# A change to a kernel

A Trainium2 kernel in Tile for eight cores. Each change is traced through the code before it is run; then its result is given, and at the end why.

## The inputs

From the reference program:

~~~python
D_MODEL = 2048
BATCH = 1
SEQ = 256
DEPTH = 1
CHUNK = 64
HEAD_DIM = 64
T5_HEADS = 16
A_HEADS = T5_HEADS
A_KV_HEADS = 2
A_WINDOW_CHUNKS = 2
A_WIDTH = A_HEADS * HEAD_DIM
B_HEADS = T5_HEADS
B_WIDTH = B_HEADS * HEAD_DIM
B_LATENT = 256
IDX_HEADS = 8
IDX_DIM = 64
TOPK_MAX = 256
B_QBLOCK = 128
C_HEADS = 16
C_WIDTH = C_HEADS * HEAD_DIM
C_PREV_CHUNKS = 8
C_REL_MAX = 256
C_REL_SIZE = CHUNK + C_REL_MAX
T5_PAST_BUCKETS = 24
T5_FUT_BUCKETS = 8
T5_BUCKETS = T5_PAST_BUCKETS + T5_FUT_BUCKETS
T5_PAST_EXACT = 12
T5_FUT_EXACT = 4
T5_MAX_DIST = 128
RMS_EPS = 1e-6
NEG = -1e30
PROJ_SIZES = (
    A_WIDTH, A_KV_HEADS * HEAD_DIM, A_KV_HEADS * HEAD_DIM, A_WIDTH,
    B_WIDTH, B_LATENT, IDX_HEADS * IDX_DIM, IDX_DIM, IDX_HEADS, B_WIDTH,
    C_WIDTH, C_WIDTH, C_WIDTH, C_WIDTH,
    D_MODEL, D_MODEL, D_MODEL,
)
PROJ_COLS = sum(PROJ_SIZES)
kernel_name = "hybrid_chunk_causal_swa_dsa_chunkattn"
_drawn_inputs = setup_float32
def setup_float32(seed: int = 0) -> dict:
    key = jax.random.key(0)
    ks = jax.random.split(key, 14)
    f32 = jnp.float32
    nrm = lambda k, shape, scale: jax.random.normal(k, shape, f32) * scale
    return {
        "x": nrm(ks[0], (BATCH, SEQ, D_MODEL), 1.0),
        "ln_g": 1.0 + nrm(ks[1], (DEPTH, D_MODEL), 0.02),
        "w_in": nrm(ks[2], (DEPTH, D_MODEL, PROJ_COLS), D_MODEL ** -0.5),
        "ckv_g": 1.0 + nrm(ks[3], (DEPTH, B_LATENT), 0.02),
        "w_uk": nrm(ks[4], (DEPTH, B_HEADS, HEAD_DIM, B_LATENT), B_LATENT ** -0.5),
        "w_uv": nrm(ks[5], (DEPTH, B_HEADS, B_LATENT, HEAD_DIM), B_LATENT ** -0.5),
        "sink": nrm(ks[6], (DEPTH, A_HEADS), 0.5),
        "c_rel_bias": nrm(ks[7], (DEPTH, C_HEADS, C_REL_SIZE), 0.2),
        "t5_bias": nrm(ks[8], (T5_HEADS, T5_BUCKETS), 0.2),
        "w_pa": nrm(ks[9], (DEPTH, A_WIDTH, D_MODEL), A_WIDTH ** -0.5),
        "w_pb": nrm(ks[10], (DEPTH, B_WIDTH, D_MODEL), B_WIDTH ** -0.5),
        "w_pc": nrm(ks[11], (DEPTH, C_WIDTH, D_MODEL), C_WIDTH ** -0.5),
        "w_o": nrm(ks[12], (DEPTH, D_MODEL, D_MODEL), D_MODEL ** -0.5),
        "final_g": 1.0 + nrm(ks[13], (D_MODEL,), 0.02),
    }
def setup_float32(seed=0):
    import zlib
    import numpy as np
    out = dict(_drawn_inputs(seed))
    spreads = {}
    factors = {'ln_g': 5.729,
     'ckv_g': 8.0,
     'sink': 8.0,
     'c_rel_bias': 6.318,
     't5_bias': 4.189,
     'final_g': 2.779}
    for name, (base, spread) in spreads.items():
        noise = np.random.default_rng([zlib.crc32(name.encode()), seed]).standard_normal(out[name].shape)
        drawn = base * np.exp(spread * noise) if base else spread * noise
        out[name] = __import__('jax').numpy.asarray(drawn.astype(out[name].dtype))
    for name, factor in factors.items():
        out[name] = (out[name] * factor).astype(out[name].dtype)
    return out
def setup_inputs():
    return {k: jnp.asarray(v).astype(jnp.bfloat16) for k, v in setup_float32(0).items()}
~~~

## The kernel

This version passes the check below.

~~~python
import contextlib
import math
import numpy as np
import concourse.bass as bass
from concourse import mybir
BF = mybir.dt.bfloat16
F16 = mybir.dt.float16
F32 = mybir.dt.float32
ALU = mybir.AluOpType
ACT = mybir.ActivationFunctionType
AX = mybir.AxisListType
NEG = -1.0e30
TAKEN = -3.0e38
VL = 384
def input_shard_spec():
    return {}
def _bucket(rel):
    def log_bucket(d, n, exact, max_dist):
        d = np.maximum(d, 0)
        df = np.maximum(d, 1).astype(np.float32)
        large = exact + (
            np.log(df / np.float32(exact)) / np.float32(math.log(max_dist / exact)) * np.float32(n - exact)
        ).astype(np.int32)
        return np.where(d < exact, d, np.minimum(large, n - 1))
    past = log_bucket(-rel, 24, 12, 128)
    fut = 24 + log_bucket(rel - 1, 8, 4, 64)
    return np.where(rel > 0, fut, past)
def _consts():
    bf = mybir.dt.np(BF)
    p = np.arange(128)
    oh = np.zeros((32, VL), np.float32)
    oh[_bucket(127 - np.arange(VL)), np.arange(VL)] = 1.0
    cb = np.concatenate([np.eye(128), np.eye(128)[::-1]], 1).astype(bf)
    selq = ((p[:, None] % 32) == np.arange(32)[None, :]).astype(np.float32)
    mask8 = np.zeros((128, 2, 8), np.float32)
    for q in range(128):
        for e in range(2):
            mask8[q, e, 2 * (q // 32) + e] = 1.0
    c48 = np.concatenate([selq, mask8.reshape(128, 16)], 1).astype(np.float32)
    adm = np.where(np.arange(256)[None, :] // 64 <= np.arange(4)[:, None], 0.0, NEG).astype(np.float32)
    return cb, oh.astype(bf), c48, adm
def kernel(tc, ins, outs):
    with contextlib.ExitStack() as es:
        _body(tc, ins, outs, es)
def _body(tc, ins, outs, es):
    nc = tc.nc
    pid = nc.sync.partition_id()
    pid_act = nc.scalar.partition_id()
    pid_v = nc.vector.partition_id()
    cb_np, oh_np, c48_np, adm_np = _consts()
    cb_d = nc.inline_tensor(cb_np, name="c_bf")
    oh_d = nc.inline_tensor(oh_np, name="c_oh")
    c48_d = nc.inline_tensor(c48_np, name="c_f32")
    adm_d = nc.inline_tensor(adm_np, name="c_adm")
    x_d = ins["x"][0]
    w_d = ins["w_in"][0].rearrange("(k p) c -> p k c", p=128)
    sb = es.enter_context(tc.sbuf_pool(name="sb", bufs=1))
    wk = es.enter_context(tc.sbuf_pool(name="wk", bufs=2))
    dr = es.enter_context(tc.tile_pool(name="dr", bufs=1, space=bass.MemoryType.DRAM))
    pp = es.enter_context(tc.tile_pool(name="pp", bufs=3, space=bass.MemoryType.PSUM))
    pt = es.enter_context(tc.tile_pool(name="pt", bufs=2, space=bass.MemoryType.PSUM))
    ps = es.enter_context(tc.tile_pool(name="ps", bufs=2, space=bass.MemoryType.PSUM))
    po = es.enter_context(tc.tile_pool(name="po", bufs=1, space=bass.MemoryType.PSUM))
    sh_mine = sb.tile([128, 256], F32, name="sh_mine")
    sh_all = sb.tile([128, 8, 256], F32, name="sh_all")
    mk_mine = sb.tile([32, 256], BF, name="mk_mine")
    mk_all = sb.tile([32, 8, 256], BF, name="mk_all")
    y_mine = {m: sb.tile([128, 256], F16, name="y_mine" + m) for m in "ac"}
    y_all = {m: sb.tile([128, 8, 256], F16, name="y_all" + m) for m in "ac"}
    yb_mine = [sb.tile([128, 128], F16, name=f"yb_mine{t}") for t in range(2)]
    yb_all = [sb.tile([128, 8, 128], F16, name=f"yb_all{t}") for t in range(2)]
    m_mine = [sb.tile([128, 2, 128], F16, name=f"m_mine{t}") for t in range(2)]
    m_all = [sb.tile([128, 8, 2, 128], F16, name=f"m_all{t}") for t in range(2)]
    z_mine = [sb.tile([128, 129], F32, name=f"z_mine{t}") for t in range(2)]
    z_all = [sb.tile([128, 8, 129], F32, name=f"z_all{t}") for t in range(2)]
    shared = [sh_all, mk_all, y_all["a"], y_all["c"], *yb_all, *m_all, *z_all]
    cc = es.enter_context(
        tc.collective(replica_groups=[list(range(8))], shared_outs=[t[:] for t in shared], sems=10)
    )
    es.enter_context(
        tc.manual_schedule(
            engines={mybir.EngineType.SP, mybir.EngineType.Pool}
        )
    )
    incs = {}
    def send(i, dst, src, pattern="R p f -> S p R f"):
        incs[i] = cc.remote_dma_broadcast_einops(dst, src, remote_sem=cc.sems[i], repeat=pattern)
    def recv(i, dst):
        cc.wait_inc(cc.sems[i], incs[i], acquire=[dst])
    chain = []
    gates_ = []
    def weights(out, in_, lag=3):
        d = nc.sync.dma_start(out=out, in_=in_)
        if gates_:
            tc.add_manual_dep(
                d.ins,
                gates_.pop().ins.name,
                mybir.DependencyInfo(mybir.DependencyClass.Sync, mybir.DependencyReason.DATA),
                reason="exchange first",
            )
        if len(chain) >= lag:
            tc.add_manual_dep(
                d.ins,
                chain[-lag].ins.name,
                mybir.DependencyInfo(mybir.DependencyClass.Sync, mybir.DependencyReason.DATA),
                reason="weights in flight",
            )
        chain.append(d)
    def load_w(name, off, cols, tag=None):
        t = sb.tile([128, 16, cols], BF, name=name, tag=tag or name)
        for c in range(2):
            weights(t[:, c * 8 : c * 8 + 8, :], w_d[:, c * 8 : c * 8 + 8, bass.ds(off, cols)])
        return t
    rows = sb.tile([20, 128], BF, name="rows")
    cb = sb.tile([128, 256], BF, name="cb")
    oh = sb.tile([32, VL], BF, name="oh")
    nc.vector.memset(rows[:], 0.0)
    nc.scalar.dma_start(out=cb[:], in_=cb_d[:, :])
    nc.scalar.dma_start(out=rows[0:16, :], in_=ins["ln_g"][0].rearrange("(k p) -> k p", p=128))
    nc.scalar.dma_start(out=rows[16:18, :], in_=ins["ckv_g"][0].rearrange("(k p) -> k p", p=128))
    nc.scalar.dma_start(out=rows[18:20, 0:32], in_=ins["t5_bias"][bass.ds(pid_act * 2, 2), :])
    nc.scalar.dma_start(out=oh[:], in_=oh_d[:, :])
    identb = cb[:, 0:128]
    flipb = cb[:, 128:256]
    xt = sb.tile([128, 2, 2048], BF, name="xt", tag="s_xt")
    for c in range(4):
        nc.sync.dma_start(
            out=xt[:, :, c * 512 : (c + 1) * 512],
            in_=x_d[:, c * 512 : (c + 1) * 512].rearrange("(b p) f -> p b f", p=128),
        )
    wsh = sb.tile([128, 16, 128], BF, name="wsh", tag="s_a")
    shoff = pid * 128 - (pid // 7) * 3200 + 3328
    for c in range(2):
        nc.sync.dma_start(out=wsh[:, c * 8 : c * 8 + 8, :], in_=w_d[:, c * 8 : c * 8 + 8, bass.ds(shoff, 128)])
    mhalf = sb.tile([128, 2], F32, name="mhalf")
    nc.gpsimd.memset(mhalf[:], -0.5)
    bC = sb.tile([128, 2, 256], BF, name="bC")
    bT = sb.tile([128, 2, 256], BF, name="bT")
    bA = sb.tile([128, 2, 256], BF, name="bA")
    nc.gpsimd.memset(bC[0:64, :, 0:64], NEG)
    ones32 = sb.tile([128, 128], F32, name="ones32")
    nc.gpsimd.memset(ones32[:], 1.0)
    q_t = {}
    for m in "cab":
        q_t[m] = sb.tile([128, 2, 256], F16, name="q" + m)
        nc.gpsimd.memset(q_t[m][64:128, 0, :], 0.0)
        nc.gpsimd.memset(q_t[m][0:64, 1, :], 0.0)
    v_t = {}
    for m in "cab":
        v_t[m] = sb.tile([128, 2, 2, 128], F16, name="v" + m)
        nc.gpsimd.memset(v_t[m][:], 0.0)
    iqz = sb.tile([128, 2, 4, 32], F32, name="iqz")
    nc.gpsimd.memset(iqz[:], 0.0)
    xT = sb.tile([128, 16, 256], BF, name="xT", tag="s_xT")
    hT = sb.tile([128, 16, 256], F16, name="hT")
    for c in range(4):
        tr = pt.tile([128, 4, 256], BF, tag="pt")
        for kk in range(4):
            for b in range(2):
                k = c * 4 + kk
                nc.tensor.transpose(tr[:, kk, b * 128 : (b + 1) * 128], xt[:, b, k * 128 : (k + 1) * 128], identb)
        if c < 2:
            nc.vector.tensor_copy(xT[:, c * 4 : c * 4 + 4, :], tr[:])
        else:
            nc.scalar.copy(xT[:, c * 4 : c * 4 + 4, :], tr[:])
    gT = sb.tile([128, 20], F32, name="gT")
    tr = pt.tile([128, 20], BF, tag="pt")
    nc.tensor.transpose(tr[:], rows[:], identb[0:20, 0:20])
    nc.vector.tensor_copy(gT[:], tr[:])
    t5T = sb.tile([32, 2], BF, name="t5T")
    nc.vector.tensor_copy(t5T[:], gT[0:32, 18:20])
    acc = pp.tile([2, VL], F32, tag="pp")
    nc.tensor.matmul(acc[:], t5T[:], oh[:], start=True, stop=True)
    vrow = sb.tile([2, VL], BF, name="vrow")
    nc.scalar.copy(vrow[:], acc[:])
    scr = dr.tile([2, VL], BF, name="scr")
    nc.scalar.dma_start(out=scr[:, :], in_=vrow[:])
    for k in range(11, 16):
        nc.gpsimd.tensor_scalar(hT[:, k, :], xT[:, k, :], gT[:, k : k + 1], None, op0=ALU.mult)
    whi = sb.tile([128, 16, 128], F16, name="whi", tag="s_b")
    wlo = sb.tile([128, 16, 128], BF, name="wlo", tag="s_c")
    for k in range(8):
        nc.vector.tensor_scalar(whi[:, k, :], wsh[:, k, :], gT[:, k : k + 1], None, op0=ALU.mult)
    for k in range(8, 16):
        nc.scalar.activation(whi[:, k, :], wsh[:, k, :], ACT.Copy, scale=gT[:, k : k + 1])
    for k in range(16):
        nc.vector.scalar_tensor_tensor(
            wlo[:, k, :], wsh[:, k, :], gT[:, k : k + 1], whi[:, k, :], op0=ALU.mult, op1=ALU.subtract
        )
    acc = pp.tile([128, 256], F32, tag="pp")
    for k in range(16):
        nc.tensor.matmul(acc[:], whi[:, k, :], xT[:, k, :], start=(k == 0), stop=False)
    for k in range(16):
        nc.tensor.matmul(acc[:], wlo[:, k, :], xT[:, k, :], start=False, stop=(k == 15))
    with tc.high_priority():
        sh_done = nc.vector.tensor_copy(sh_mine[:], acc[:])
    send(0, sh_all[:], sh_mine[:])
    ssx = sb.tile([128, 2], F32, name="ssx")
    junk = sb.tile([128, 2048], BF, name="junk", tag="s_wo")
    for b in range(2):
        nc.scalar.activation(junk[:], xt[:, b, :], ACT.Square, accum_out=ssx[:, b : b + 1])
    nc.vector.tensor_scalar(ssx[:], ssx[:], 1.0 / 2048, 1e-6, op0=ALU.mult, op1=ALU.add)
    rx = sb.tile([128, 2], F32, name="rx")
    nc.gpsimd.tensor_tensor(rx[:], ssx[:], mhalf[:], ALU.pow)
    c48 = sb.tile([128, 48], F32, name="c48")
    nc.sync.dma_start(out=c48[:], in_=c48_d[:, :])
    selq = c48[:, 0:32]
    mask8 = c48[:, 32:48].rearrange("p (e h) -> p e h", e=2)
    adm = sb.tile([32, 256], F32, name="adm")
    nc.sync.dma_start(out=adm[:], in_=adm_d[bass.ds(pid // 2, 1), :].broadcast_to([32, 256]))
    sink = sb.tile([128, 2], BF, name="sink")
    nc.sync.dma_start(out=sink[:], in_=ins["sink"][0:1, bass.ds(pid * 2, 2)].broadcast_to([128, 2]))
    w_kc = load_w("w_kc", pid * 128 + 6216, 128)
    w_g = {}
    w_g["a"] = load_w("w_ga", pid * 256 + 9288, 256)
    cr = ins["c_rel_bias"][0, bass.ds(pid * 2, 2), 0:256]
    for p0, w in ((64, 256), (0, 192)):
        nc.sync.dma_start(
            out=bC[p0 : p0 + 64, :, 256 - w : 256],
            in_=bass.AP(cr.tensor, cr.offset, [[1, 64], [320, 2], [1, w]], runtime_checks=cr.runtime_checks),
        )
    wuk = sb.tile([128, 256], BF, name="wuk")
    nc.sync.dma_start(out=wuk[:], in_=ins["w_uk"][0, bass.ds(pid * 2, 2)].rearrange("h d c -> (h d) c"))
    wuv = sb.tile([128, 2, 2, 64], BF, name="wuv")
    for h in range(2):
        nc.sync.dma_start(
            out=wuv[:, :, h, :],
            in_=ins["w_uv"][0, bass.ds(pid * 2 + h, 1)].rearrange("o (k p) d -> p (o k) d", p=128),
        )
    nc.sync.dma_start(
        out=bT[:], in_=bass.AP(scr[:, :].tensor, scr[:, :].offset, [[1, 128], [VL, 2], [1, 256]])
    )
    gates_.append(sh_done)
    w_g["c"] = load_w("w_gc", pid * 256 + 13384, 256)
    w_qc = load_w("w_qc", pid * 128 + 5192, 128)
    w_vc = load_w("w_vc", pid * 128 + 7240, 128)
    w_zc = load_w("w_zc", pid * 128 + 8264, 128)
    w_va = load_w("w_va", (pid // 4) * 64 + 1152, 64)
    w_qa = load_w("w_qa", pid * 128, 128)
    w_qb = load_w("w_qb", pid * 128 + 2304, 128, "s_b")
    w_za = load_w("w_za", pid * 128 + 1280, 128, "s_a")
    w_zb = load_w("w_zb", pid * 128 + 4168, 128, "s_c")
    w_g["b"] = load_w("w_gb", pid * 256 + 11336, 256, "s_xT")
    w_p = {}
    for m in "cab":
        w_p[m] = sb.tile([128, 8, 256], BF, name="w_p" + m)
        weights(w_p[m][:], ins["w_p" + m][0, :, bass.ds(pid * 256, 256)].rearrange("(k p) c -> p k c", p=128))
    fg = sb.tile([128, 256], BF, name="fg")
    nc.sync.dma_start(
        out=fg[:], in_=ins["final_g"][bass.ds(pid * 256, 256)].unsqueeze(0).broadcast_to([128, 256])
    )
    xown = sb.tile([128, 2, 256], BF, name="xown")
    nc.sync.dma_start(out=xown[:], in_=x_d[:, bass.ds(pid * 256, 256)].rearrange("(b p) f -> p b f", p=128))
    w_o = sb.tile([128, 16, 256], BF, name="w_o", tag="s_wo")
    for c in range(2):
        weights(
            w_o[:, c * 8 : c * 8 + 8, :],
            ins["w_o"][0, c * 1024 : (c + 1) * 1024, bass.ds(pid * 256, 256)].rearrange("(k p) c -> p k c", p=128),
        )
    for k in range(11):
        nc.vector.tensor_scalar(hT[:, k, :], xT[:, k, :], gT[:, k : k + 1], None, op0=ALU.mult)
    ident32 = sb.tile([128, 128], F32, name="ident32")
    nc.vector.tensor_copy(ident32[:], identb)
    def bcast(col, name):
        acc = pp.tile([128, 256], F32, tag="pp")
        for b in range(2):
            dg = wk.tile([128, 128], F32, tag="dg")
            nc.vector.tensor_scalar(dg[:], ident32[:], col[:, b : b + 1], None, op0=ALU.mult)
            nc.tensor.matmul(acc[:, b * 128 : (b + 1) * 128], ones32[:], dg[:], start=True, stop=True)
        t = sb.tile([128, 256], F32, name=name)
        nc.scalar.copy(t[:], acc[:])
        return t
    def proj_T(w, c0=0):
        acc = pp.tile([128, 256], F32, tag="pp")
        for k in range(16):
            nc.tensor.matmul(acc[:], w[:, k, c0 : c0 + 128], hT[:, k, :], start=(k == 0), stop=(k == 15))
        return acc
    def q_tile(m, w):
        acc = proj_T(w)
        for h in range(2):
            r = slice(64 * h, 64 * h + 64)
            nc.vector.tensor_tensor(q_t[m][r, h, :], acc[r, :], rxb8[r, :], ALU.mult)
    sz = {}
    def silu2(m, w):
        acc = proj_T(w)
        u = wk.tile([128, 256], F32, tag="u")
        nc.vector.tensor_tensor(u[:], acc[:], rxb[:], ALU.mult)
        t = wk.tile([128, 256], F32, tag="t")
        nc.scalar.activation(t[:], u[:], ACT.Tanh, scale=0.5)
        s = sb.tile([128, 256], F32, name="sz" + m)
        nc.vector.scalar_tensor_tensor(s[:], t[:], 1.0, u[:], op0=ALU.add, op1=ALU.mult)
        sz[m] = s
    tg = {}
    def gate(m, ct):
        acc = proj_T(w_g[m], ct * 128)
        u = wk.tile([128, 256], F32, tag="u")
        nc.vector.tensor_tensor(u[:], acc[:], rxb[:], ALU.mult)
        t = sb.tile([128, 256], F32, name=f"tg{m}{ct}")
        nc.scalar.activation(t[:], u[:], ACT.Tanh, scale=0.5)
        tg[m, ct] = t
    def v_proj(m, w, b):
        n = w.shape[-1]
        acc = pp.tile([128, n], F32, tag="pp")
        for k in range(16):
            nc.tensor.matmul(acc[:], hT[:, k, b * 128 : (b + 1) * 128], w[:, k, :], start=(k == 0), stop=(k == 15))
        for h in range(2):
            c = slice(64 * h, 64 * h + 64)
            s = c if n == 128 else slice(0, 64)
            nc.scalar.activation(v_t[m][:, b, h, c], acc[:, s], ACT.Copy, scale=rx[:, b : b + 1])
    def attention(m, kT, bias, mask, use_sink, write):
        q, v = q_t[m], v_t[m]
        p = [None, None]
        pT = [None, None]
        def scores(b):
            w = 128 * (b + 1)
            s = ps.tile([128, 2, 256], F32, tag="ps")
            for h in range(2):
                nc.tensor.matmul(s[:, h, 0:w], q[:, h, b * 128 : (b + 1) * 128], kT[:, 0:w], start=True, stop=False)
                if mask:
                    nc.tensor.matmul(s[:, h, 0:w], identb, mk[:, b, 0:w], start=False, stop=False)
                for kb in range(b + 1):
                    nc.tensor.matmul(
                        s[:, h, kb * 128 : (kb + 1) * 128],
                        bias[:, h, (b - kb) * 128 : (b - kb + 1) * 128],
                        flipb,
                        start=False,
                        stop=(kb == b),
                    )
            st = wk.tile([128, 4, 2], F32, tag="st", bufs=4)
            nc.vector.reduce_max(st[:, 0, :], s[:, :, 0:w], AX.X, negate=True)
            if use_sink:
                nc.vector.tensor_tensor(st[:, 0, :], st[:, 0, :], nsink[:], ALU.min)
                nc.vector.tensor_tensor(st[:, 2, :], st[:, 0, :], nsink[:], ALU.subtract)
            p[b] = wk.tile([128, 2, 256], F16, name="p", tag="p", bufs=4)
            for h in range(2):
                nc.scalar.activation(
                    p[b][:, h, 0:w], s[:, h, 0:w], ACT.Exp, bias=st[:, 0, h : h + 1], accum_out=st[:, 1, h : h + 1]
                )
            if use_sink:
                nc.scalar.activation(st[:, 2, :], st[:, 2, :], ACT.Exp)
            return st
        def normalise(b, st):
            w = 128 * (b + 1)
            if use_sink:
                nc.vector.tensor_tensor(st[:, 1, :], st[:, 1, :], st[:, 2, :], ALU.add)
            nc.vector.reciprocal(st[:, 3, :], st[:, 1, :])
            for h in range(2):
                nc.vector.tensor_scalar(
                    p[b][:, h, 0:w], p[b][:, h, 0:w], st[:, 3, h : h + 1], None, op0=ALU.mult
                )
        def transposes(b):
            tr = pt.tile([128, 2, 2, 128], F16, tag="pt")
            for h in range(2):
                for kb in range(b + 1):
                    nc.tensor.transpose(tr[:, h, kb, :], p[b][:, h, kb * 128 : (kb + 1) * 128], ident16[:])
            pT[b] = wk.tile([128, 2, 2, 128], F16, name="pT", tag="pT")
            nc.vector.tensor_copy(pT[b][:, :, 0 : b + 1, :], tr[:, :, 0 : b + 1, :])
        def values(b):
            o = po.tile([128, 128], F32, tag="po")
            n = 0
            for h in range(2):
                for kb in range(b + 1):
                    nc.tensor.matmul(
                        o[:], v[:, kb, h, :], pT[b][:, h, kb, :], start=(n == 0), stop=(n == 2 * (b + 1) - 1)
                    )
                    n += 1
            write(b, o)
        with tc.high_priority():
            st0 = scores(0)
            st1 = scores(1)
            normalise(0, st0)
            normalise(1, st1)
        yield
        yield
        with tc.high_priority():
            transposes(0)
            transposes(1)
        yield
        with tc.high_priority():
            values(0)
            values(1)
        yield
    def write_y(m):
        def write(b, o):
            c = slice(b * 128, b * 128 + 128)
            nc.vector.scalar_tensor_tensor(y_mine[m][:, c], o[:], 0.5, sz[m][:, c], op0=ALU.mult, op1=ALU.mult)
        return write
    def write_yb(b, o):
        c = slice(b * 128, b * 128 + 128)
        nc.vector.scalar_tensor_tensor(yb_mine[b][:], o[:], 0.5, sz["b"][:, c], op0=ALU.mult, op1=ALU.mult)
        send(4 + b, yb_all[b][:], yb_mine[b][:])
    sc = sb.tile([32, 256], F32, name="sc")
    def indexer():
        with tc.high_priority():
            iw4 = sb.tile([128, 4, 32], F32, name="iw4")
            own = bass.ds(pid_v * 32, 32)
            nc.vector.tensor_copy(iqz[0:64, 0], sh_all[0:64, 2:6, own])
            nc.vector.tensor_copy(iqz[64:128, 1], sh_all[64:128, 2:6, own])
            nc.vector.tensor_copy(iw4[:], sh_all[:, 6:7, own].broadcast_to([128, 4, 32]))
            ik2 = sb.tile([128, 256], F32, name="ik2")
            acc = pp.tile([128, 256], F32, tag="pp")
            nc.tensor.matmul(acc[:], selik[:], sh_all[:, 6, :], start=True, stop=True)
            nc.vector.tensor_tensor(ik2[:], acc[:], rxb[:], ALU.mult)
            iwp = pp.tile([128, 8], F32, tag="pp")
            nc.tensor.matmul(
                iwp[:], iw4[:].rearrange("p j q -> p (j q)"), ident32[:, 64:72], start=True, stop=True
            )
            iwm = sb.tile([128, 2, 8], F32, name="iwm")
            for e in range(2):
                nc.vector.tensor_tensor(iwm[:, e, :], iwp[:], mask8[:, e, :], ALU.mult)
            iwc = sb.tile([128, 2], F32, name="iwc")
            nc.vector.reduce_sum(iwc[:], iwm[:], AX.X)
        yield
        with tc.high_priority():
            sidx = ps.tile([128, 2, 256], F32, tag="ps")
            rel = sb.tile([128, 2, 256], F32, name="rel")
            for e in range(2):
                nc.tensor.matmul(
                    sidx[:, e, :], iqz[:, e].rearrange("p j q -> p (j q)"), ik2[:], start=True, stop=True
                )
                nc.vector.tensor_scalar(
                    rel[:, e, :], sidx[:, e, :], 0.0, iwc[:, e : e + 1], op0=ALU.max, op1=ALU.mult
                )
        yield
        with tc.high_priority():
            scp = pp.tile([32, 256], F32, tag="pp")
            for e in range(2):
                nc.tensor.matmul(scp[:], selq, rel[:, e, :], start=(e == 0), stop=(e == 1))
            nc.vector.tensor_tensor(sc[:], scp[:], adm[:], ALU.add)
        yield
        with tc.high_priority():
            for i in range(8):
                m8 = wk.tile([32, 8], F32, tag="m8")
                nc.vector.max(m8[:], sc[:])
                nc.vector.match_replace(sc[:], m8[:], sc[:], TAKEN)
            nc.vector.tensor_scalar(mk_mine[:], sc[:], -2.0e38, NEG, op0=ALU.is_ge, op1=ALU.mult)
            send(1, mk_all[:], mk_mine[:])
        yield
    kc = sb.tile([128, 256], F16, name="kc")
    acc_kc = proj_T(w_kc)
    rxb = bcast(rx, "rxb")
    rxb8 = sb.tile([128, 256], F32, name="rxb8")
    nc.vector.tensor_scalar(rxb8[:], rxb[:], 0.125, None, op0=ALU.mult)
    nc.vector.tensor_tensor(kc[:], acc_kc[:], rxb[:], ALU.mult)
    ident16 = sb.tile([128, 128], F16, name="ident16")
    nc.vector.tensor_copy(ident16[:], identb)
    selik = sb.tile([128, 2, 64], F32, name="selik")
    nc.vector.tensor_copy(selik[:], ident32[:, 0:64].unsqueeze(1).broadcast_to([128, 2, 64]))
    selik = selik[:].rearrange("p a b -> p (a b)")
    selka = sb.tile([128, 2, 64], F16, name="selka")
    kvg = bass.ds((pid_v // 4) * 64, 64)
    for e in range(2):
        nc.vector.tensor_copy(selka[:, e, :], ident16[:, kvg])
    nc.vector.memset(bA[64:128, :, 128:256], NEG)
    nc.vector.tensor_copy(bA[:, :, 0:128], bT[:, :, 0:128])
    nc.vector.tensor_copy(bA[0:64, :, 128:192], bT[0:64, :, 128:192])
    nc.vector.memset(bA[0:64, :, 0:64], NEG)
    nc.vector.memset(bA[0:64, :, 192:256], NEG)
    gate("a", 0)
    gate("a", 1)
    recv(0, sh_all[:])
    idx = indexer()
    next(idx, None)
    gate("c", 0)
    next(idx, None)
    ckg = sb.tile([128, 2, 256], F16, name="ckg")
    csq = sb.tile([128, 2, 256], F32, name="csq")
    nc.scalar.activation(csq[:], sh_all[:, 0:2, :], ACT.Square)
    gate("c", 1)
    next(idx, None)
    ssp = pp.tile([128, 2], F32, tag="pp")
    for b in range(2):
        for s in range(2):
            nc.tensor.matmul(
                ssp[:, b : b + 1],
                csq[:, s, b * 128 : (b + 1) * 128],
                ones32[:, 0:1],
                start=(s == 0),
                stop=(s == 1),
            )
    rc = sb.tile([128, 2], F32, name="rc")
    rr = sb.tile([128, 2], F32, name="rr")
    nc.vector.tensor_tensor(rr[:], rx[:], rx[:], ALU.mult)
    nc.vector.tensor_tensor(rc[:], ssp[:], rr[:], ALU.mult)
    nc.vector.tensor_scalar(rc[:], rc[:], 1.0 / 256, 1e-6, op0=ALU.mult, op1=ALU.add)
    nc.gpsimd.tensor_tensor(rc[:], rc[:], mhalf[:], ALU.pow)
    nc.gpsimd.tensor_tensor(rc[:], rc[:], rx[:], ALU.mult)
    next(idx, None)
    q_tile("c", w_qc)
    next(idx, None)
    v_proj("c", w_vc, 0)
    next(idx, None)
    v_proj("c", w_vc, 1)
    att_c = attention("c", kc, bC, False, False, write_y("c"))
    next(att_c)
    next(idx, None)
    for s in range(2):
        nc.vector.tensor_scalar(ckg[:, s, :], sh_all[:, s, :], gT[:, 16 + s : 17 + s], None, op0=ALU.mult)
    rcb = bcast(rc, "rcb")
    next(idx, None)
    silu2("c", w_zc)
    next(att_c)
    next(idx, None)
    v_proj("a", w_va, 0)
    v_proj("a", w_va, 1)
    next(att_c)
    next(idx, None)
    wukT = sb.tile([128, 2, 128], BF, name="wukT")
    tr = pt.tile([128, 2, 128], BF, tag="pt")
    for s in range(2):
        nc.tensor.transpose(tr[:, s, :], wuk[:, s * 128 : (s + 1) * 128], identb)
    nc.scalar.copy(wukT[:], tr[:])
    q_tile("a", w_qa)
    next(idx, None)
    next(att_c)
    send(2, y_all["c"][:], y_mine["c"][:])
    next(idx, None)
    nsink = sb.tile([128, 2], F32, name="nsink")
    nc.vector.tensor_scalar(nsink[:], sink[:], -1.0, None, op0=ALU.mult)
    ka16 = sb.tile([128, 256], F16, name="ka16")
    nc.vector.tensor_tensor(ka16[:], sh_all[:, 7, :], rxb[:], ALU.mult)
    next(idx, None)
    ka = sb.tile([128, 256], F16, name="ka")
    kb_ = sb.tile([128, 256], F16, name="kb_")
    acc = pp.tile([128, 256], F32, tag="pp")
    for s in range(2):
        nc.tensor.matmul(acc[:], wukT[:, s, :], ckg[:, s, :], start=(s == 0), stop=(s == 1))
    nc.vector.tensor_tensor(kb_[:], acc[:], rcb[:], ALU.mult)
    acc = pp.tile([128, 256], F32, tag="pp")
    nc.tensor.matmul(acc[:], selka[:].rearrange("p a b -> p (a b)"), ka16[:], start=True, stop=True)
    nc.scalar.copy(ka[:], acc[:])
    for b in range(2):
        acc = pp.tile([128, 128], F32, tag="pp")
        for s in range(2):
            nc.tensor.matmul(
                acc[:],
                ckg[:, s, b * 128 : (b + 1) * 128],
                wuv[:, s].rearrange("p h d -> p (h d)"),
                start=(s == 0),
                stop=(s == 1),
            )
        for h in range(2):
            c = slice(64 * h, 64 * h + 64)
            nc.scalar.activation(v_t["b"][:, b, h, c], acc[:, c], ACT.Copy, scale=rc[:, b : b + 1])
    q_tile("b", w_qb)
    for _ in idx:
        pass
    att_a = attention("a", ka, bA, False, True, write_y("a"))
    next(att_a)
    recv(1, mk_all[:])
    mk = sb.tile([128, 2, 256], BF, name="mk")
    for r in range(4):
        nc.vector.tensor_copy(mk[32 * r : 32 * r + 32], mk_all[:, r::4, :])
    silu2("a", w_za)
    next(att_a)
    att_b = attention("b", kb_, bT, True, False, write_yb)
    next(att_b)
    next(att_a)
    silu2("b", w_zb)
    next(att_b)
    next(att_a)
    send(3, y_all["a"][:], y_mine["a"][:])
    gate("b", 0)
    next(att_b)
    gate("b", 1)
    next(att_b)
    recv(2, y_all["c"][:])
    recv(3, y_all["a"][:])
    mac = sb.tile([128, 2, 256], F32, name="mac")
    def p_half(m, t):
        c = slice(t * 128, t * 128 + 128)
        for ct in range(2):
            acc = pp.tile([128, 128], F32, tag="pp")
            for r in range(8):
                y = yb_all[t][:, r, :] if m == "b" else y_all[m][:, r, c]
                nc.tensor.matmul(
                    acc[:], w_p[m][:, r, ct * 128 : (ct + 1) * 128], y, start=(r == 0), stop=(r == 7)
                )
            if m == "c":
                nc.vector.scalar_tensor_tensor(
                    mac[:, ct, c], tg[m, ct][:, c], 1.0, acc[:], op0=ALU.add, op1=ALU.mult
                )
                continue
            pr = wk.tile([128, 128], F32, tag="pr")
            nc.vector.scalar_tensor_tensor(pr[:], tg[m, ct][:, c], 1.0, acc[:], op0=ALU.add, op1=ALU.mult)
            nc.vector.tensor_tensor(
                m_mine[t][:, ct, :] if m == "b" else mac[:, ct, c], pr[:], mac[:, ct, c], ALU.add
            )
    for t in range(2):
        p_half("c", t)
        p_half("a", t)
        recv(4 + t, yb_all[t][:])
        p_half("b", t)
        send(6 + t, m_all[t][:], m_mine[t][:], "R p c f -> S p R c f")
    def wo_half(t):
        acc = pp.tile([128, 256], F32, tag="pp")
        for k in range(16):
            nc.tensor.matmul(
                acc[:], m_all[t][:, k // 2, k % 2, :], w_o[:, k, :], start=(k == 0), stop=(k == 15)
            )
        zf = wk.tile([128, 256], F32, tag="zf")
        nc.vector.scalar_tensor_tensor(zf[:], acc[:], 0.5, xown[:, t, :], op0=ALU.mult, op1=ALU.add)
        junk = wk.tile([128, 256], BF, tag="junk2")
        nc.scalar.activation(junk[:], zf[:], ACT.Square, accum_out=z_mine[t][:, 128:129])
        nc.vector.tensor_tensor(z_mine[t][:, 0:128].bitcast(F16), zf[:], fg[:], ALU.mult)
        send(8 + t, z_all[t][:], z_mine[t][:])
    obs = sb.tile([128, 2, 8, 256], BF, name="obs", tag="s_xt")
    def final_half(t):
        ob = obs[:, t]
        sso = sb.tile([128, 1], F32, name=f"sso{t}")
        nc.vector.reduce_sum(sso[:], z_all[t][:, :, 128:129].rearrange("p r o -> p (r o)"), AX.X)
        nc.vector.tensor_scalar(sso[:], sso[:], 1.0 / 2048, 1e-6, op0=ALU.mult, op1=ALU.add)
        nc.gpsimd.tensor_tensor(sso[:], sso[:], mhalf[:, 0:1], ALU.pow)
        nc.vector.tensor_scalar(ob, z_all[t][:, :, 0:128].bitcast(F16), sso[:], None, op0=ALU.mult)
        nc.sync.dma_start(
            out=outs[0][0, t * 128 : (t + 1) * 128, :], in_=ob.rearrange("p r f -> p (r f)")
        )
    recv(6, m_all[0][:])
    wo_half(0)
    recv(7, m_all[1][:])
    wo_half(1)
    recv(8, z_all[0][:])
    final_half(0)
    recv(9, z_all[1][:])
    final_half(1)
~~~

## The check

Each version is built for the chip and then run in the instruction-level simulator with its race detector on. The run must end, and the outputs must be finite and agree with the reference within bounds. A version can fail by a data race, a semaphore race, a deadlock, NaN or inf, wrong values, a read of memory that it has not written, or a refusal by the build. The simulator fills memory that was never written with NaN and refuses most reads of bytes that still belong to an earlier tile. Tile gives a tile its slot at its first write; tiles of one tag take their slots in the order in which the code first writes them, while other ready work may be reordered; a deadlock over slots is found when the kernel is built.

## Change 1, to the kernel above

~~~diff
--- before.py
+++ after.py
@@ -123,16 +123,16 @@
     identb = cb[:, 0:128]
     flipb = cb[:, 128:256]
     xt = sb.tile([128, 2, 2048], BF, name="xt", tag="s_xt")
-    for c in range(4):
+    for c in range(2):
         nc.sync.dma_start(
-            out=xt[:, :, c * 512 : (c + 1) * 512],
-            in_=x_d[:, c * 512 : (c + 1) * 512].rearrange("(b p) f -> p b f", p=128),
+            out=xt[:, :, c * 1024 : (c + 1) * 1024],
+            in_=x_d[:, c * 1024 : (c + 1) * 1024].rearrange("(b p) f -> p b f", p=128),
         )
     wsh = sb.tile([128, 16, 128], BF, name="wsh", tag="s_a")
     shoff = pid * 128 - (pid // 7) * 3200 + 3328
     for c in range(2):
         nc.sync.dma_start(out=wsh[:, c * 8 : c * 8 + 8, :], in_=w_d[:, c * 8 : c * 8 + 8, bass.ds(shoff, 128)])
-    mhalf = sb.tile([128, 2], F32, name="mhalf")
+    mhalf = sb.tile([128, 256], F32, name="mhalf")
     nc.gpsimd.memset(mhalf[:], -0.5)
     bC = sb.tile([128, 2, 256], BF, name="bC")
     bT = sb.tile([128, 2, 256], BF, name="bT")
@@ -140,6 +140,8 @@
     nc.gpsimd.memset(bC[0:64, :, 0:64], NEG)
     ones32 = sb.tile([128, 128], F32, name="ones32")
     nc.gpsimd.memset(ones32[:], 1.0)
+    onesb = sb.tile([128, 128], BF, name="onesb")
+    nc.gpsimd.memset(onesb[:], 1.0)
     q_t = {}
     for m in "cab":
         q_t[m] = sb.tile([128, 2, 256], F16, name="q" + m)
@@ -179,14 +181,16 @@
         nc.gpsimd.tensor_scalar(hT[:, k, :], xT[:, k, :], gT[:, k : k + 1], None, op0=ALU.mult)
     whi = sb.tile([128, 16, 128], F16, name="whi", tag="s_b")
     wlo = sb.tile([128, 16, 128], BF, name="wlo", tag="s_c")
-    for k in range(8):
-        nc.vector.tensor_scalar(whi[:, k, :], wsh[:, k, :], gT[:, k : k + 1], None, op0=ALU.mult)
-    for k in range(8, 16):
-        nc.scalar.activation(whi[:, k, :], wsh[:, k, :], ACT.Copy, scale=gT[:, k : k + 1])
-    for k in range(16):
-        nc.vector.scalar_tensor_tensor(
-            wlo[:, k, :], wsh[:, k, :], gT[:, k : k + 1], whi[:, k, :], op0=ALU.mult, op1=ALU.subtract
-        )
+    wpr = sb.tile([128, 16, 128], F32, name="wpr", tag="s_gw")
+    for c in range(2):
+        k = slice(8 * c, 8 * c + 8)
+        nc.vector.tensor_tensor(
+            wpr[:, k, :], wsh[:, k, :], gT[:, k].unsqueeze(2).broadcast_to([128, 8, 128]), ALU.mult
+        )
+        nc.scalar.copy(whi[:, k, :], wpr[:, k, :])
+    for c in range(2):
+        k = slice(8 * c, 8 * c + 8)
+        nc.vector.tensor_tensor(wlo[:, k, :], wpr[:, k, :], whi[:, k, :], ALU.subtract)
     acc = pp.tile([128, 256], F32, tag="pp")
     for k in range(16):
         nc.tensor.matmul(acc[:], whi[:, k, :], xT[:, k, :], start=(k == 0), stop=False)
@@ -201,7 +205,7 @@
         nc.scalar.activation(junk[:], xt[:, b, :], ACT.Square, accum_out=ssx[:, b : b + 1])
     nc.vector.tensor_scalar(ssx[:], ssx[:], 1.0 / 2048, 1e-6, op0=ALU.mult, op1=ALU.add)
     rx = sb.tile([128, 2], F32, name="rx")
-    nc.gpsimd.tensor_tensor(rx[:], ssx[:], mhalf[:], ALU.pow)
+    nc.gpsimd.tensor_tensor(rx[:], ssx[:], mhalf[:, 0:2], ALU.pow)
     c48 = sb.tile([128, 48], F32, name="c48")
     nc.sync.dma_start(out=c48[:], in_=c48_d[:, :])
     selq = c48[:, 0:32]
@@ -240,7 +244,7 @@
     w_qb = load_w("w_qb", pid * 128 + 2304, 128, "s_b")
     w_za = load_w("w_za", pid * 128 + 1280, 128, "s_a")
     w_zb = load_w("w_zb", pid * 128 + 4168, 128, "s_c")
-    w_g["b"] = load_w("w_gb", pid * 256 + 11336, 256, "s_xT")
+    w_g["b"] = load_w("w_gb", pid * 256 + 11336, 256, "s_gw")
     w_p = {}
     for m in "cab":
         w_p[m] = sb.tile([128, 8, 256], BF, name="w_p" + m)
@@ -270,10 +274,11 @@
         t = sb.tile([128, 256], F32, name=name)
         nc.scalar.copy(t[:], acc[:])
         return t
+    korder = [*range(11, 16), *range(11)]
     def proj_T(w, c0=0):
         acc = pp.tile([128, 256], F32, tag="pp")
-        for k in range(16):
-            nc.tensor.matmul(acc[:], w[:, k, c0 : c0 + 128], hT[:, k, :], start=(k == 0), stop=(k == 15))
+        for n, k in enumerate(korder):
+            nc.tensor.matmul(acc[:], w[:, k, c0 : c0 + 128], hT[:, k, :], start=(n == 0), stop=(n == 15))
         return acc
     def q_tile(m, w):
         acc = proj_T(w)
@@ -463,28 +468,25 @@
     next(idx, None)
     gate("c", 0)
     next(idx, None)
+    ckn = sb.tile([128, 2, 256], F32, name="ckn")
+    csq = sb.tile([128, 2, 256], BF, name="csq")
+    rcb = sb.tile([128, 256], F32, name="rcb")
     ckg = sb.tile([128, 2, 256], F16, name="ckg")
-    csq = sb.tile([128, 2, 256], F32, name="csq")
-    nc.scalar.activation(csq[:], sh_all[:, 0:2, :], ACT.Square)
+    nc.vector.tensor_tensor(
+        ckn[:], sh_all[:, 0:2, :], rxb[:].unsqueeze(1).broadcast_to([128, 2, 256]), ALU.mult
+    )
+    nc.scalar.activation(csq[:], ckn[:], ACT.Square)
     gate("c", 1)
     next(idx, None)
-    ssp = pp.tile([128, 2], F32, tag="pp")
-    for b in range(2):
-        for s in range(2):
-            nc.tensor.matmul(
-                ssp[:, b : b + 1],
-                csq[:, s, b * 128 : (b + 1) * 128],
-                ones32[:, 0:1],
-                start=(s == 0),
-                stop=(s == 1),
-            )
-    rc = sb.tile([128, 2], F32, name="rc")
-    rr = sb.tile([128, 2], F32, name="rr")
-    nc.vector.tensor_tensor(rr[:], rx[:], rx[:], ALU.mult)
-    nc.vector.tensor_tensor(rc[:], ssp[:], rr[:], ALU.mult)
-    nc.vector.tensor_scalar(rc[:], rc[:], 1.0 / 256, 1e-6, op0=ALU.mult, op1=ALU.add)
-    nc.gpsimd.tensor_tensor(rc[:], rc[:], mhalf[:], ALU.pow)
-    nc.gpsimd.tensor_tensor(rc[:], rc[:], rx[:], ALU.mult)
+    ssp = pp.tile([128, 256], F32, tag="pp")
+    for s in range(2):
+        nc.tensor.matmul(ssp[:], onesb[:], csq[:, s, :], start=(s == 0), stop=(s == 1))
+    nc.vector.tensor_scalar(rcb[:], ssp[:], 1.0 / 256, 1e-6, op0=ALU.mult, op1=ALU.add)
+    nc.gpsimd.tensor_tensor(rcb[:], rcb[:], mhalf[:], ALU.pow)
+    for s in range(2):
+        nc.vector.scalar_tensor_tensor(
+            ckg[:, s, :], ckn[:, s, :], gT[:, 16 + s : 17 + s], rcb[:], op0=ALU.mult, op1=ALU.mult
+        )
     next(idx, None)
     q_tile("c", w_qc)
     next(idx, None)
@@ -494,9 +496,6 @@
     att_c = attention("c", kc, bC, False, False, write_y("c"))
     next(att_c)
     next(idx, None)
-    for s in range(2):
-        nc.vector.tensor_scalar(ckg[:, s, :], sh_all[:, s, :], gT[:, 16 + s : 17 + s], None, op0=ALU.mult)
-    rcb = bcast(rc, "rcb")
     next(idx, None)
     silu2("c", w_zc)
     next(att_c)
@@ -525,7 +524,7 @@
     acc = pp.tile([128, 256], F32, tag="pp")
     for s in range(2):
         nc.tensor.matmul(acc[:], wukT[:, s, :], ckg[:, s, :], start=(s == 0), stop=(s == 1))
-    nc.vector.tensor_tensor(kb_[:], acc[:], rcb[:], ALU.mult)
+    nc.scalar.copy(kb_[:], acc[:])
     acc = pp.tile([128, 256], F32, tag="pp")
     nc.tensor.matmul(acc[:], selka[:].rearrange("p a b -> p (a b)"), ka16[:], start=True, stop=True)
     nc.scalar.copy(ka[:], acc[:])
@@ -541,7 +540,7 @@
             )
         for h in range(2):
             c = slice(64 * h, 64 * h + 64)
-            nc.scalar.activation(v_t["b"][:, b, h, c], acc[:, c], ACT.Copy, scale=rc[:, b : b + 1])
+            nc.scalar.copy(v_t["b"][:, b, h, c], acc[:, c])
     q_tile("b", w_qb)
     for _ in idx:
         pass
~~~

### Trace

1. The hunks, in order.
   - `xt` is loaded by 2 DMAs of 1024 columns instead of 4 of 512.
   - `mhalf` grows from [128, 2] to [128, 256] F32.
   - `onesb` [128, 128] BF is new, filled on Pool.
   - `whi`/`wlo` are built from a new `wpr` [128, 16, 128] F32, tag `s_gw`.
   - The `rx` pow reads `mhalf[:, 0:2]`.
   - `w_gb` moves from tag `s_xT` to `s_gw`.
   - `proj_T` walks k in `korder`.
   - The latent norm is rewritten: `ckn`, BF `csq`, `ssp` [128, 256], `rcb` from a Pool pow, and an already normalised `ckg`. `rc` and `rr` go, with the late `ckg` loop and `bcast(rc, "rcb")`.
   - `kb_` and `v_t["b"]` become plain ScalarE copies.

2. `xt` loads. Trip c=0 covers columns 0..1023 and trip c=1 covers 1024..2047, on both sides. All 2048 columns of both row blocks are written before the transposes read them. The bytes are the same as before.

3. `wpr`. Trip c=0 has k = 0:8. `gT[:, k].unsqueeze(2).broadcast_to([128, 8, 128])` goes [128, 8], then [128, 8, 1], then step 0 over 128, so element (p, k, j) is multiplied by gT[p, k]. That is the old per-k scalar. Trip c=1 takes 8:16; gT columns 0..15 hold `ln_g`. Both inputs are in SBUF and start at partition 0, so the Trainium skill's VectorE warning about two SBUF inputs starting in different quadrants does not apply. `nc.scalar.copy(whi[:, k, :], wpr[:, k, :])` rounds to F16, and `wlo` = `wpr` - `whi` in fp32 then BF. That is the same split as the fused form gave.

4. Slot tag `s_gw`. The first owner is `wpr` (16*128*4 = 8192 B), the second is `w_gb` (16*256*2 = 8192 B). Can the SP queue, kept in program order, block on this? The `w_gb` DMA needs the readers of `wpr` done: two scalar copies and two subtracts. Those need `wsh` and `gT`, whose DMAs are issued earlier and which wait on nothing later on SP. `w_za` on `s_a` needs `wsh` free, now read only by the two multiplies. `w_qb` and `w_zb` need the `whi` and `wlo` matmuls done, as they did. No cycle forms.

5. `korder` is [11..15, 0..10], 16 distinct values. n=0 gives k=11 with start=True, n=5 gives k=0, and n=15 gives k=10 with stop=True. All of `hT` is written: 11..15 by Pool, 0..10 by VectorE. Only the first matmul starts the group, so the other fifteen add to it.

6. Latent norm order. `ckn` reads `sh_all[:, 0:2, :]` after `recv(0, sh_all[:])`, and `rxb`, which `bcast(rx, "rxb")` writes earlier. `csq` is the square of `ckn`. `onesb` is all ones, so each of the 128 rows of `ssp` holds the sum over partitions for its token, accumulated over s=0,1. The output is 256 fp32 = 1 KiB, inside one bank. `rcb` = ssp/256 + 1e-6 goes to SBUF by VectorE, so the Pool pow touches no PSUM. `mhalf` is [128, 256], matching `rcb`.

7. Is the value unchanged? The old scale was rx * (ss*rx²/256 + eps)^-0.5 on raw `sh_all`. The new one folds rx into `ckn` and the power into `rcb`, with g from `gT[:, 16+s]`. `kb_` therefore needs no `rcb`, and V needs no per-token `rc`, since the columns of `ckg` are already scaled by token. BF rounding of `csq` is under 2^-8 per term and averages over 256 terms. F16 holds the normalised values: with `ckv_g` near 8 they are some tens. No remaining line reads `rc` or `rr`. `final_half` uses `mhalf[:, 0:1]`, still valid.

8. Pool order: the `onesb` memset, the `hT` rows, send 0, the `rx` pow, receive 0, one `rcb` pow, then send 1. If the communication calls sit on Pool, does the new pow hold up anything it needs? It needs `ssp`, hence `sh_all`, which receive 0 already provides. Slots of `pp` are taken in code order; `ssp` is freed by one VectorE op, with no later tile in its inputs. The number of `next(idx, None)` calls does not change.

9. Space in `sb`, bytes per partition.
   - Exchange tiles: sh 9216, mk 4608, y 9216, yb 4608, m 9216, z 1032+8256; sum 46152.
   - `rows`, `cb`, `oh` 1536; `s_xt` 8192; `s_a`, `s_b`, `s_c` 12288; three biases 3072; `ones32` 512; q and v 6144; `iqz` 1024; `s_xT` 8192; `hT` 8192; running 95304.
   - `gT`, `t5T`, `vrow` 852; `s_wo` 8192; `ssx`, `rx`, `c48`, `adm`, `sink` 1236; `w_kc`, `w_ga` 12288; `wuk`, `wuv` 1024; `w_gc`, `w_qc`, `w_vc`, `w_zc`, `w_va`, `w_qa` 26624; `w_p` 12288; `fg`, `xown` 1536; running 159344.
   - `ident32`, `rxb`, `rcb` 2560; sz 3072; tg 6144; indexer 4680; `kc`, `rxb8`, `ident16`, `selik`, `selka` 2560; `ckg` 1024; `wukT`, `nsink`, `ka16`, `ka`, `kb_` 2056; `mk`, `mac` 3072; `sso` 8; running 184520.
   - New sizes: `s_gw` 8192, `mhalf` 1024, `onesb` 256, `ckn` 2048, `csq` 1024; running 197064.

10. Pool `wk`: dg 1024, u 2048, t 2048, st 128, p 4096, pT 2048, m8 64, pr 1024, zf 2048, junk2 1024; sum 15552. The total is 212616. Rounding each tile to 32 bytes adds 16 for `gT`, 56 for `z_mine`, 96 for the four F32 pairs, 56 for `t5T` and `sink`, and 56 for the two `sso`; 280 in all, giving 212896. The Trainium skill's SBUF page gives about 208 KiB usable on trn2 after the DMA scratch, which is 212992. The fit is by 96 bytes. Whether the builder keeps further bytes for itself is not shown by any printed line, so the figure stands as a fit with almost no margin.

11. Operand legality of the rest. The `ckg` op takes `ckn`, a [128, 1] F32 scalar and `rcb`, all in SBUF from partition 0. The ScalarE copies read PSUM and write SBUF. The matmul of `onesb` with `csq` is BF by BF. `csq` is an activation output without an accumulator, so no sum is kept in BF.

12. Weighing. No order, value or coverage fault appears. The riskiest new access is the Pool pow on `rcb`, closed by the `nc.vector.tensor_scalar(rcb[:], ssp[:], ...)` that fills all of it first. The one open danger is space: 96 bytes by the printed sizes, and a small hidden reservation would turn it into a refused build. The forecast is a pass, with a refusal for space the clear second.

Verdict before the run: it passes the check (chance of passing: 57 in 100).

### Result

The version was refused by the build.

~~~text
ValueError: Not enough space for pool "wk" with 15.1875 kb per partition, max_allocated=0 in MemoryType.SB. There was 15.125 kb per partition left
Pool allocated at kernel.py:73
~~~

## Trying a fix

Steps 10 and 12 found it: "wk" needs 15.1875 KiB, 15552 bytes, but 15.125 KiB, 15488, remain. That is 64 short; 160 unlisted bytes replace the 96 spare. `xT` keeps tag `s_xT` alone after `w_gb` left, so `ckn` can reuse that slot.

~~~diff
--- before.py
+++ after.py
@@ -469,5 +469,5 @@
     gate("c", 0)
     next(idx, None)
-    ckn = sb.tile([128, 2, 256], F32, name="ckn")
+    ckn = sb.tile([128, 2, 256], F32, name="ckn", tag="s_xT")
     csq = sb.tile([128, 2, 256], BF, name="csq")
     rcb = sb.tile([128, 256], F32, name="rcb")
~~~

`ckn` no longer adds 2048 bytes, so about 17536 remain for the 15552 of "wk". Its first write waits for the last reads of `xT`: the two matmul groups and the `hT` multiplies. All stand earlier in the code and none needs `ckn`, so no cycle over the slot forms. What remains is a fault that the refused build hid, such as a bound missed through BF `csq`; the trace found none. Chance of passing: 88 in 100.

The patched version passed the check.

The run confirms that giving `ckn` the slot of `xT` leaves room for both pools and that the outputs stay within bounds; the patched version was not run on a chip. The patch cures the fault for the check and keeps every part of the change. It gives up only the freedom to write `ckn` before the last reads of `xT`. `mac`, also 2048 bytes and written later, is another candidate for the slot. Which reservation takes the 160 bytes stays unknown.

## Why change 1 failed

The slots of both pools must fit together, each tag counted at its largest padded tile times its `bufs`; the build states what was left for "wk", and the code shows the sharing. Before the change `w_gb` reused the slot of `xT`, and 10336 bytes were spare. The change opens `s_gw` while `xT` still holds `s_xT`, so moving `w_gb` frees nothing; with the other tiles, net growth is 10400 bytes.

On a chip. The build refuses this version, so no program exists and nothing reaches a chip.

The trace in hindsight. Step 10 went wrong: "The fit is by 96 bytes." The sums in steps 9 and 10 recount correctly: 197344 padded bytes for `sb` and 15552 for `wk`. The error is the limit. The Trainium skill's SBUF page says about 208 KiB usable, and step 10 took that as exactly 212992; the build had 160 bytes fewer, for a reason that the message does not state. Step 10 noted that further reservations were not shown, yet closed as a fit, and step 12 ranked the pass first. The printed code already showed a new 8192-byte slot with no slot of that size released, and a margin far below the precision of an approximate limit, which should have put refusal first. The patched version passed, which agrees with step 12's finding of no fault in order, value or coverage.

Step 8 set "receive 0" on Pool; `cc.wait_inc` as called here executes nothing and holds no engine; later uses of the acquired buffer wait.

To carry over. When a change opens a new SBUF tag and moves a tile into it, check whether the old tag's slot is really freed, and add up both pools with padding and each tag's `bufs`. If the remaining margin is about a hundred bytes against a capacity known only approximately, do not call it a fit: rank a refusal at least as likely.
